# A change to a kernel

A Trainium2 kernel in raw Bass. Each change is traced through the code before it is run; then its result is given, and at the end why.

## The inputs

From the reference program:

~~~python
D_MODEL = 1024
BATCH = 1
SEQ = 256
DEPTH = 2
N_MIXERS = 3
PLE_DIM = 256
D_FF = 4 * D_MODEL
RMS_EPS = 1e-6
SC_WIDTH = 3
ATTN_HEAD_DIM = 128
ATTN_HEADS_PER_GROUP = D_MODEL // ATTN_HEAD_DIM
DILATED_PATTERNS = ((128, 1), (512, 4), (2048, 16))
N_ATTN_GROUPS = len(DILATED_PATTERNS)
ROPE_THETA = 500000.0
ROPE_DIM = ATTN_HEAD_DIM // 4
D_RNN = 1280
N_LRU_BLOCKS = 10
LRU_BLOCK = D_RNN // N_LRU_BLOCKS
LRU_CONV_WIDTH = 4
LRU_C = 8.0
N_LAYERS_A = len(range(0, DEPTH, N_MIXERS))
N_LAYERS_B = len(range(1, DEPTH, N_MIXERS))
N_LAYERS_C = len(range(2, DEPTH, N_MIXERS))
N_A_LAYERS = DEPTH // 2
N_B_LAYERS = DEPTH - N_A_LAYERS
D_FF_2 = 2816
S5_GROUP_CH = 16
S5_GROUPS = D_MODEL // S5_GROUP_CH
S5_STATE = 64
DT_MIN = 0.001
DT_MAX = 0.1
N_HEADS = 16
HEAD_DIM = D_MODEL // N_HEADS
N_KV_HEADS = 4
Q_PER_KV = N_HEADS // N_KV_HEADS
CMP_LEN = 32
CMP_STRIDE = 16
CMP_HIDDEN = 2 * HEAD_DIM
SEL_LEN = 64
SEL_TOPN = 8
WIN = 512
WIN_QB = 128
SEL_QB = 64
N_BRANCH = 3
def setup_inputs(seed=0):
    out = dict(first_inputs(seed))
    for name, value in second_inputs(seed + 1).items():
        if name != "x":
            out[name + "_2"] = value
    return out
def setup_inputs(seed=0):
    import zlib
    import numpy as np
    out = dict(_drawn_inputs(seed))
    spreads = {}
    factors = {'norm_ple': 6.722,
     'ffn1_norm_2': 4.868,
     'mix_norm_2': 6.149,
     'ffn2_norm_2': 5.469,
     's5_a_re_2': 64.0,
     's5_log_dt_2': 2.776,
     's5_b_re_2': 3.462,
     's5_b_im_2': 3.427,
     's5_c_re_2': 3.407,
     's5_c_im_2': 3.342,
     'kv_norm_2': 8.0,
     'k_norm_cmp_2': 34.627,
     'k_norm_slc_2': 8.0,
     'k_norm_win_2': 8.0,
     'cmp_pos_k_2': 8.0,
     'q_norm_2': 8.0,
     'cmp_pos_v_2': 8.0}
    for name, (base, spread) in spreads.items():
        noise = np.random.default_rng([zlib.crc32(name.encode()), seed]).standard_normal(out[name].shape)
        drawn = base * np.exp(spread * noise) if base else spread * noise
        out[name] = __import__('jax').numpy.asarray(drawn.astype(out[name].dtype))
    for name, factor in factors.items():
        out[name] = (out[name] * factor).astype(out[name].dtype)
    return out
~~~

## The kernel

This version passes the check below. Parts that the changes do not touch are left out, as marked.

~~~python
import math
from contextlib import ExitStack
import numpy as np
import concourse.bass as bass
from concourse import mybir
ALU = mybir.AluOpType
ACT = mybir.ActivationFunctionType
AX = mybir.AxisListType
F32 = mybir.dt.float32
F32R = mybir.dt.float32r
BF16 = mybir.dt.bfloat16
I32 = mybir.dt.int32
P = 128
SEQ = 256
D = 1024
KC = D // P
# ... lines 17 to 122 left out
def program(nc, A):
    with ExitStack() as ctx:
# ... lines 125 to 129 left out
        both = [None, None]
        sb("both_offset", [P, 48])
        both[1] = sb("both1", [P, KC, ROW], F32R)
# ... lines 133 to 155 left out
        zero = sb("zero", [P, 512], BF16)
# ... lines 157 to 257 left out
        def sum_bank(n):
            return DB[2] if n in (2, 3) else XB
# ... lines 260 to 280 left out
        psum = ctx.enter_context(nc.psum_tensor("psum", [P, 8, 512], F32))
        DB = [psum[:, b] for b in range(4)]
        U = [psum[:, 4], psum[:, 5]]
        MB = psum[:, 6]
        XB = psum[:, 7]
        U3 = [U[0], U[1], XB]
        q_bank = [U[0], U[1], XB, MB]
# ... lines 288 to 318 left out
        SB_ = [U[0], U[1], MB, XB]
# ... lines 320 to 333 left out
        WO = [U[0], U[1], DB[0], XB]
# ... lines 335 to 340 left out
        def _(sp):
# ... lines 342 to 384 left out
        def _(pe):
            def exact(out, a, b, start, stop):
                (a_hi, a_lo), (b_hi, b_lo) = a, b
                nc.tensor.matmul(out, a_hi, b_hi, start=start, stop=False, skip_group_check=True)
                nc.tensor.matmul(out, a_hi, b_lo, start=False, stop=False, skip_group_check=True)
                return nc.tensor.matmul(out, a_lo, b_hi, start=False, stop=stop, skip_group_check=True)
# ... lines 391 to 396 left out
            PB = [XB, DB[0], DB[1], DB[2]]
# ... lines 398 to 476 left out
            def clear_sums():
                for b in range(4):
                    nc.tensor.matmul(DB[b], zero[:, 0:P], zero[:], start=True, stop=False, skip_group_check=True)
            def keep_warm(n, bank):
                for _ in range(n):
                    nc.tensor.matmul(bank, zero[:, 0:P], zero[:], start=True, stop=True, skip_group_check=True)
            def square_sums(n, first):
# ... lines 484 to 486 left out
                for m in range(first, first + 2):
                    for q in range(2):
                        at = 32 * (2 * (m % 2) + q)
                        last = nc.tensor.matmul(norm_bank(n)[at:at + 32, 0:SEQ], ones[:, 0:32], sq[:, m % 2, q],
                                                start=m < 2, stop=m >= 2, skip_group_check=True)
                    last.then_inc(sem["sq_used"], 1)
            def norm_sum(n):
# ... lines 494 to 496 left out
                for t in range(TT):
                    last = nc.tensor.matmul(norm_bank(n)[:, t:t + 1], ssum[:, 0, t * P:(t + 1) * P], cst("ident4", 1),
                                            start=True, stop=True, skip_group_check=True)
                last.then_inc(sem["sum_ready"], 1)
            def norm_bcast(n):
                pe.wait_ge(sem["diag_ready"], n + 1)
                nc.tensor.matmul(norm_bank(n)[:, SEQ:2 * SEQ], ones[:], diag[:].rearrange("p t q -> p (t q)"),
                                 start=True, stop=True, skip_group_check=True).then_inc(sem["bcast_ready"], 1)
# ... lines 505 to 513 left out
            def table_turn(c):
# ... lines 515 to 518 left out
                for jj in range(JJ):
                    for ri in range(2):
                        at = (2 * (jj % 2) + ri) * P
                        last = nc.tensor.transpose([MB, XB][jj // 2][:, at:at + P],
                                                   ab[b][:, jj, ri].rearrange("p i q -> p (i q)"), ident)
                last.then_inc(sem["tab_turned"], 1)
            def table_kernel(c, scaled):
# ... lines 526 to 530 left out
                for jj in range(JJ):
                    for ri in range(2):
                        last = nc.tensor.matmul(U[1][32 * jj:32 * jj + 32, 0:P], ab[b][:, jj, ri, SL - 1],
                                                qx[:, jj, ri, 0:SL].rearrange("p n q -> p (n q)"),
                                                start=ri == 0, stop=ri == 1, skip_group_check=True)
# ... lines 536 to 560 left out
            def bias_tables():
                pe.wait_ge(sem["misc_landed"], 80)
                pe.wait_ge(sem["rel_ready"], 1)
                nc.tensor.matmul(DB[0][0:NH, 0:NDIST], rel[:], oh[:], start=True, stop=True,
                                 skip_group_check=True).then_inc(sem["bv_done"], 1)
# ... lines 566 to 631 left out
            def fin_sums(m):
                pe.wait_ge(sem["fin_ready"], 1)
                pe.wait_ge(sem["sq_ready"], PAIRS * R_FIN + m + 1)
                if m == 0:
                    nc.tensor.matmul(DB[3][:, 0:2 * TT], zero[:, 0:P], zero[:, 0:2 * TT], start=True, stop=False,
                                     skip_group_check=True)
                for q in range(2):
                    c = 2 * m + q
                    for t in range(TT):
                        last = nc.tensor.matmul(DB[3][:, 2 * t:2 * t + 2], sq[:, m % 2, q, t * P:(t + 1) * P],
                                                fin_w[:, c], start=False, stop=c == KC - 1, skip_group_check=True)
                last.then_inc(sem["sq_used" if m < PAIRS - 1 else "sum_ready"], 1)
            def fin_bcast():
                pe.wait_ge(sem["diag_ready"], R_FIN + 1)
                nc.tensor.matmul(DB[3][:, SEQ:2 * SEQ], ones[:], diag[:].rearrange("p t q -> p (t q)"),
                                 start=True, stop=True, skip_group_check=True)
                nc.tensor.matmul(DB[3][:, 0:SEQ], ones[:], ssum[:, 0],
                                 start=True, stop=True, skip_group_check=True).then_inc(sem["bcast_ready"], 1)
            pe.wait_ge(sem["fill_done"], 4)
            keep_warm(26, XB)
            n = R_IN
            def conv_triple(g0, k, j):
# ... lines 654 to 658 left out
                up_unit(g0 + 2, k, 0, XB)
# ... lines 660 to 663 left out
            up_unit(2, 0, 0, XB, head=lambda: norm_sum(n), mid=lambda: norm_bcast(n))
# ... lines 665 to 682 left out
            def values(hd, side):
# ... lines 684 to 690 left out
                for gr in range(NG):
                    nc.tensor.matmul(DB[2][:, SEQ:SEQ + DH], pt[:, 0, gr * P:(gr + 1) * P], vv[:, 0, gr, dims],
                                     start=gr == 0, stop=gr == NG - 1, skip_group_check=True)
                for b in range(2):
                    for gr in range(NG):
                        last = nc.tensor.matmul(DB[2][:, SEQ + DH:SEQ + 2 * DH], pt[:, 1 + b, gr * P:(gr + 1) * P],
                                                vv[:, b, gr, dims], start=b == 0 and gr == 0,
                                                stop=b == 1 and gr == NG - 1, skip_group_check=True)
# ... lines 699 to 704 left out
            def scores_of(i, side):
# ... lines 706 to 710 left out
                for gr in range(NG):
                    nc.tensor.matmul(DB[0][:, gr * P:(gr + 1) * P], qk[:, side, gr, 0, 0:P], qk[:, side, gr, 1, 0:P],
                                     start=True, stop=True, skip_group_check=True)
                for gr in range(NG):
                    bank = DB[1 + gr // 2][:, (gr % 2) * SEQ:(gr % 2 + 1) * SEQ]
                    last = nc.tensor.matmul(bank, qk[:, side, gr, 0, P:SEQ], qk[:, side, gr, 1, :],
                                            start=True, stop=True, skip_group_check=True)
                last.then_inc(sem["s_done"], 1)
            def attend(i, u):
                a, b = 2 * i, 2 * i + 1
                if u < 0:
                    scores_of(i, 0)
                elif u == 0:
                    scores_of(i, 1)
                    turn(a, 0, 0)
                    turn(a, 0, 1)
                elif u == 1:
                    turn(a, 0, 2)
                elif u == 2:
                    values(a, 0)
                    turn(b, 1, 0)
                elif u == 3:
                    turn(b, 1, 1)
                    turn_out(a)
                elif u == 4:
                    turn(b, 1, 2)
                elif u == 5:
                    values(b, 1)
                elif u == 6:
                    turn_out(b)
            def qkv_units(k, i, first):
                for u in range(9):
                    bank = U3[u % 3]
                    if not first:
                        if u < 3:
                            pe.wait_ge(sem["v_copied"], 3 * i + u - 2)
                        else:
                            pe.wait_ge(sem["swapped"], 6 * i + u - 2)
                    elif u >= 3:
                        pe.wait_ge(sem["swapped"], u - 2)
                    if u < 6:
                        up_unit(g + u, k, XBUF[n], bank, (sem["xl_ready"], XBASE[n], 1) if first and u == 0 else None,
                                (lambda: norm_bcast(n)) if first and u == 1 else None,
                                head=(lambda: norm_sum(n)) if first and u == 1 else None,
                                squares=(n, 2) if first and u == 0 else None)
                    else:
                        token_unit(g + u, k, XBUF[n], bank)
                    pair, at = head_step(i, u)
                    if pair >= 0:
                        attend(pair, at)
            qkv_units(0, 0, True)
            for k in range(0, HEAD_PAIRS - 1):
                qkv_units(3 * k + 3, k + 1, False)
            def out_unit(m):
                pe.wait_ge(sem["lo_ready"], BASE["wo"] + m + 1)
                pe.wait_ge(sem["o_lo"], 2 * m + 2 if m < PAIRS - 1 else 2 * m + 1)
                wh, wl = slot(BASE["wo"] + m)
                done_after = m == PAIRS - 1
                for c, j in ([(c, j) for c in range(2) for j in range(KC)] if done_after else
                             [(c, j) for j in range(KC) for c in range(2)]):
                    if m == 0 and c == 0 and j % 2 == 0:
                        pe.wait_ge(*((sem["masked"], 4 * HEAD_PAIRS) if j == 4 else
                                     (sem["v_copied"], 3 * HEAD_PAIRS - 2 + [0, 1, None, 2][j // 2])))
                    if done_after and c and j == 0:
                        pe.wait_ge(sem["o_lo"], HEADS)
                    cols = slice(c * D + j * P, c * D + (j + 1) * P)
                    last = exact(WO[j // 2][:, (j % 2) * SEQ:(j % 2 + 1) * SEQ], (wh[:, cols], wl[:, cols]),
                                 (x_hi[1][:, 2 * m + c], x_lo[1][:, 2 * m + c]),
                                 m == 0 and c == 0 and j % 2 == 0, done_after and c == 1)
                    if done_after and c and j % 2 and j < KC - 1:
                        last.then_inc(sem["acc_done"], 1)
                last.then_inc(sem["unit_done"], 1)
            for m in range(PAIRS):
                out_unit(m)
                for at in TAIL[m]:
                    attend(HEAD_PAIRS - 1, at)
            mlp(1, R_WO)
            ple(1, R_MLP1)
            ffn(0, R_FIN)
            square_sums(R_FFN0, 0)
            keep_warm(5, XB)
            square_sums(R_FFN0, 2)
            keep_warm(2, XB)
            norm_sum(R_FFN0)
# ... lines 795 to 801 stand in the diff
                pe.wait_ge(table_landed[c % TSLOTS], 16 * (c // TSLOTS + 1))
                pe.wait_ge(sem["u2_dve"], 1)
                for name in ("u2_act", "u2_pool"):
                    pe.wait_ge(sem[name], c // 4 + 1)
                w_ = table[c % TSLOTS][:, T_W:T_T].rearrange("p (j r s) -> p j r s", j=JJ, r=2)
                t_ = table[c % TSLOTS][:, T_T:T_Q].rearrange("p (j s) -> p j s", j=JJ)
                for ri in range(2):
                    for jj in range(JJ):
                        at = (ri * JJ + jj) * SK
                        last = nc.tensor.matmul(SB_[c % 4][:, at:at + SK], w_[:, jj, ri], u2[:, jj, c, :],
                                                start=True, stop=True, skip_group_check=True)
                last.then_inc(sem["bu_done"], 1)
                for jj in range(JJ):
                    nc.tensor.matmul(y_of(c, jj), u2[:, jj, c, :], t_[:, jj],
                                     start=False, stop=False, skip_group_check=True)
            def outputs(c):
                if c < KC - 1:
                    pe.wait_ge(sem["x_ready"], c + 1)
                else:
                    pe.wait_ge(sem["x_last"], 2)
                q_ = table[c % TSLOTS][:, T_Q:T_E].rearrange("p (j r s) -> p j r s", j=JJ, r=2)
                for jj in range(JJ):
                    for ri in range(2):
                        last = nc.tensor.matmul(y_of(c, jj), x5[c % 2][:, ri, jj, 0:SK], q_[:, jj, ri],
                                                start=False, stop=ri == 1, skip_group_check=True)
                last.then_inc(sem["y_done"], 1)
            def turn_y(b):
                pe.wait_ge(sem["gelu_done"], b + 1)
                for r in range(SL):
                    last = nc.tensor.transpose(DB[b][:, r * P:(r + 1) * P], g5[:, r * P:(r + 1) * P], ident)
# ... lines 832 to 844 stand in the diff
            n, g, x = R_FFN1, BASE["kv"], XBUF[R_FFN1]
            def head_sum(count, width):
                pe.wait_ge(sem["k_sq"], count)
                nc.tensor.matmul(sum_bank(count)[:, 0:width], cst("half", P), norm_buffers(count, width)[1],
                                 start=True, stop=True, skip_group_check=True).then_inc(sem["k_sum"], 1)
            def compress(kind):
                pe.wait_ge(sem["blk_ready"], kind + 1)
                pe.wait_ge(sem["cmpw_landed"], 160)
                if kind:
                    pe.wait_ge(sem["hg_ready"], 1)
                for l in range(CL):
                    for half in range(2):
                        rows = slice(half * HD, (half + 1) * HD)
                        part = slice(l % CT * 2 * NWIN, (l % CT + 1) * 2 * NWIN)
                        last = nc.tensor.matmul(DB[half][part, 0:P],
                                                blk[rows, l, :, :].rearrange("p c n -> p (c n)"),
                                                [w1, w1v][kind][rows, l, :],
                                                start=l < CT, stop=l >= CL - CT, skip_group_check=True)
                        if l == CL - 1:
                            last.then_inc(sem["hid_done"], 1)
            def turn_hidden(kind):
                pe.wait_ge(sem["hid_copied"], kind + 1)
                for half in range(2):
                    last = nc.tensor.matmul(DB[0][:, half * 2 * NWIN:(half + 1) * 2 * NWIN], hraw[:, half, :],
                                            cst("ident4", 2 * NWIN), start=True, stop=True, skip_group_check=True)
                last.then_inc(sem["hid_turned"], 1)
            def keys_out():
                pe.wait_ge(sem["hg_ready"], 1)
                for half in range(2):
                    rows = slice(half * HD, (half + 1) * HD)
                    last = nc.tensor.matmul(DB[3][rows, 0:2 * NCMP], w2[:, 0, :], hg[:, half, :, 0:NCMP],
                                            start=True, stop=True, skip_group_check=True)
                last.then_inc(sem["w2_done"], 1)
            def values_out():
                pe.wait_ge(sem["hg_ready"], 2)
                pe.wait_ge(sem["k_scaled"], 3)
                for kh in range(KVH):
                    a, half = kh // 2, kh % 2
                    last = nc.tensor.matmul(DB[3][0:NCMP, 256 + kh * HD:256 + (kh + 1) * HD],
                                            hg[:, half, a, 0:NCMP], w2[:, 1, :],
                                            start=True, stop=True, skip_group_check=True)
                last.then_inc(sem["w2_done"], 1)
            up_unit(g, 0, x, U[0], (sem["xl_ready"], XBASE[n], 1), squares=(n, 0))
            up_unit(g + 1, 0, x, U[1], head=lambda: norm_sum(n), mid=lambda: norm_bcast(n))
            pe.wait_ge(sem["src_ready"], 1)
            up_unit(g + 2, 0, x, U[0])
            pe.wait_ge(sem["src_ready"], 2)
            token_unit(g + 3, 0, x, U[1])
            pe.wait_ge(sem["bv_copied"], 1)
            head_sum(1, 512)
            pe.wait_ge(sem["k_scaled"], 1)
            up_unit(g + 4, 0, x, U[0])
            pe.wait_ge(sem["vs_ready"], 1)
            token_unit(g + 5, 0, x, U[1])
            head_sum(2, 512)
            compress(0)
            pe.wait_ge(sem["vs_ready"], 2)
            pe.wait_ge(sem["k_scaled"], 2)
            between_units = {0: lambda: turn_hidden(0),
                             1: lambda: (keys_out(), compress(1)),
                             2: lambda: (turn_hidden(1), head_sum(3, 2 * NCMP)),
                             3: values_out}
            ffn(2, R_FFN1, normed=False, r="kv", side=between_units)
            n, g, x = R_FFN2, BASE["qg"], XBUF[R_FFN2]
            def gate_chunk(c):
                if c == 0:
                    pe.wait_ge(sem["wg_lo_ready"], 1)
                last = exact(DB[0][0:3 * NH, 0:SEQ], (wg_hi[:, c, :], wg_lo[:, c, :]),
                             (x_hi[x][:, c], x_lo[x][:, c]), c == 0, c == KC - 1)
                if c == KC - 1:
                    last.then_inc(sem["gate_pe"], 1)
            def gate_turn():
                pe.wait_ge(sem["gate_act"], 1)
                for t in range(TT):
                    last = nc.tensor.transpose(DB[0][:, SEQ + t * 64:SEQ + t * 64 + 3 * NH],
                                               gate_raw[:, t * P:(t + 1) * P], ident[0:3 * NH, 0:3 * NH])
                last.then_inc(sem["gate_pe"], 1)
            up_unit(g, 0, x, q_bank[0], (sem["xl_ready"], XBASE[n], 1), None, gate_chunk, squares=(n, 0))
            def q_sums(u):
                pe.wait_ge(sem["k_sq"], 3 + 2 * u + 2)
# ... lines 925 to 927 left out
                for c in range(2):
                    for t in range(TT):
                        last = nc.tensor.matmul(q_total(u)[:, t, 2 * c:2 * c + 2], squares[:, c, t],
                                                cst("half", P)[:, 0:P:HD], start=True, stop=True, skip_group_check=True)
                last.then_inc(sem["k_sum"], 1)
            def n_scores(hd):
# ... lines 934 to 938 left out
                for br in range(2):
                    bank = DB[br]
                    nc.tensor.matmul(bank[:, 0:P], q[:, 0:P], ks[rows, br, a, 0:P], start=True, stop=True,
                                     skip_group_check=True)
                    nc.tensor.matmul(bank[:, P:P + SEQ], q[:, P:SEQ], ks[rows, br, a, :], start=True, stop=True,
                                     skip_group_check=True)
                for t in range(TT):
                    last = nc.tensor.matmul(DB[0][:, 3 * P + t * NCMP:3 * P + (t + 1) * NCMP],
                                            q[:, t * P:(t + 1) * P], kcmp[rows, a, :], start=True, stop=True,
                                            skip_group_check=True)
# ... lines 949 to 960 left out
            def n_values(ch):
                heads = (2 * ch, 2 * ch + 1)
                out = [[XB, MB][ch % 2][b * HD:(b + 1) * HD, 0:SEQ] for b in range(2)]
# ... lines 964 to 967 left out
                for b in range(2):
                    nc.tensor.matmul(out[b], vcmp[:, 2 * (ch // 4) + b, :], ptc[:, b, :], start=True, stop=False,
                                     skip_group_check=True)
                for br in range(2):
                    for b in range(2):
                        nc.tensor.matmul(out[b], vs[:, br, 0, dims[b]], ptn[:, b, br, 0:SEQ], start=False, stop=False,
                                         skip_group_check=True)
                    for b in range(2):
                        last = nc.tensor.matmul(out[b][:, P:SEQ], vs[:, br, 1, dims[b]], ptn[:, b, br, SEQ:SEQ + P],
                                                start=False, stop=br == 1, skip_group_check=True)
# ... lines 978 to 1008 left out
            for step in range(1, NH + 2):
                if step in (2, 3):
                    keep_warm(3, XB)
# ... lines 1012 to 1035 left out
        def _(act):
# ... lines 1037 to 1086 left out
            def mlp(l, r):
# ... lines 1088 to 1109 left out
                def table_states(c):
# ... lines 1111 to 1113 left out
                    for half in range(2):
                        last = copy(st[c % 2][:, T_W + 512 * half:T_W + 512 * half + 512], [MB, XB][half])
# ... lines 1116 to 1484 left out
            def n_high(ch):
                act.wait_ge(sem["n_pv"], 2 * ch + 2)
                copy(x_hi[0][:, ch], [XB, MB][ch % 2][:, 0:SEQ]).then_inc(sem["n_hi"], 1)
# ... lines 1488 to 1520 left out
        def _(pool):
# ... lines 1522 to 1526 left out
            fill(zero[:], 0.0)
# ... lines 1528 to 1738 left out
        def _(dve):
# ... lines 1740 to 1939 left out
            def ple(l, n, r):
                g = BASE[f"ple{l}"]
                at = PAIRS * l
                into, by = [DB[3], U[0], U[1], [DB[3], MB][l]], [XB, DB[0], DB[1], DB[2]]
# ... lines 1944 to 2018 left out
            for _ in range(S5_HALVINGS):
# ... lines 2020 to 2023 left out
            def conv_triple(g0, k, j, first=False):
# ... lines 2025 to 2048 left out
                tt(tc[:], two(XB), rs_b, ALU.mult).then_inc(sem["b_scaled"], 1)
# ... lines 2050 to 2167 left out
                tt(m2[c % 2][:, 1], s_[:, 0], e[:, 2], ALU.mult).then_inc(sem["drive"], 1)
# ... lines 2169 to 2172 left out
                dve.wait_ge(sem["drive"], c + 1)
# ... lines 2174 to 2333 left out
            def n_low(ch):
                dve.wait_ge(sem["n_hi"], ch + 1)
                tt(x_lo[0][:, ch], [XB, MB][ch % 2][:, 0:SEQ], x_hi[0][:, ch].bitcast(F32),
# ... lines 2337 to 2514 left out
~~~

## The check

Each version is built for the chip and then run in the instruction-level simulator with its race detector on. The run must end, and the outputs must be finite and agree with the reference within bounds. A version can fail by a data race, a semaphore race, a deadlock, NaN or inf, wrong values, a read of memory that it has not written, or a refusal by the build. The simulator fills memory that was never written with NaN and refuses most reads of bytes that still belong to an earlier tile. The race detector takes semaphore waits and drains, with what follows from them, as order. Queue order serves between TensorE's matmuls and transposes, except in the row-tile case below; on another engine it does not order a compute instruction's write after an earlier compute instruction's read, whatever the distance. It also counts as data races, when nothing orders them, two engines on one PSUM bank and 32-partition quadrant, reads included; two matmuls from different row tiles of one tiling mode into one bank and quadrant; and two Pool instructions in which different Q7 cores both read or both write the same 16 partitions, the cores being counted from each operand's start partition. A wait on an engine's compute instruction covers its earlier compute instructions. Most reads of SBUF or PSUM bytes last written under another tensor's name are refused, padding included.

## Change 1, to the kernel above

~~~diff
--- before.py
+++ after.py
@@ -795,7 +795,7 @@
             keep_warm(8, XB)
             norm_bcast(R_FFN0)
             clear_sums()
-            keep_warm(18, XB)
+            keep_warm(23, XB)
             def states(c):
                 if c >= 4:
                     pe.wait_ge(sem["drive"], c - 3)
@@ -832,13 +832,17 @@
                 last.then_inc(sem["y_turned"], 1)
             for c in range(3):
                 states(c)
-            keep_warm(4, XB)
+            keep_warm(9, XB)
             for c in range(KC):
+                if c == KC - 1:
+                    for _ in range(8):
+                        nc.tensor.matmul(DB[3], zero[:, 0:P], zero[:], start=False, stop=False, skip_group_check=True)
                 outputs(c)
                 if c + 3 < KC:
                     states(c + 3)
                 if c >= 2 and c % 2 == 0:
                     turn_y(c // 2 - 1)
+            keep_warm(3, XB)
             turn_y(3)
             residual_units("glu", 1, (sem["g_lo"], 0, 1))
             ffn(1, R_GLU)
~~~

### Trace

1. The diff, in order.
   - Hunk 1: the filler count after `clear_sums()` goes from 18 to 23; bank XB (psum 7).
   - Hunk 2a: the filler after `states(0..2)` goes from 4 to 9; bank XB.
   - Hunk 2b: at c = KC-1 = 7, eight matmuls of `zero` by `zero` go into all of DB[3] (psum 3), with `start=False, stop=False`.
   - Hunk 2c: a new `keep_warm(3, XB)` stands between the loop and `turn_y(3)`.
   - No semaphore, buffer or wait is altered.

2. Operands. `zero` is `sb("zero", [P, 512], BF16)`, filled by `fill(zero[:], 0.0)`. The PE has already waited `fill_done` at 4 before `keep_warm(26, XB)`. The shape K=128, M=128, N=512 fp32 is exactly one 2 KiB bank, and `clear_sums` issues the same form. Legal.

3. Hunk 1: does a longer run hit a reader of XB? The preceding `keep_warm(8, XB)` and the old 18 already write this bank at this point. `norm_bcast(R_FFN0)` puts its result in `norm_bank`, whose mapping is left out. `keep_warm(2, XB)` before `norm_sum(R_FFN0)` would have overwritten square sums held in XB, so that bank is another one. Five further matmuls on the same queue meet no new wait or reader.

4. Hunk 2a. `SB_ = [U[0], U[1], MB, XB]`, so states(0), (1) and (2) fill U[0], U[1] and MB. XB holds no state until states(3), issued at c=0 after `outputs(0)`, with `start=True`. Nine fillers therefore overwrite only filler data. Matmuls complete in program order, as the Trainium skill's TensorE page says, so states(3) lands last.

5. Hunk 2b, values: does an accumulate of zeros keep the sums? `clear_sums` wrote DB[3] whole with `start=True`, which sets the written bits of every column and quadrant. Later writes there, in states and outputs, all have `start=False`. By the Trainium skill's PSUM page, a matmul without first_mm adds where the bit is set. Each of the eight adds 0·0 = 0, and the partial sums are unchanged.

6. Is DB[3] the bank for chunk 7 at that moment? `turn_y(b)` writes DB[b] after `gelu_done` reaches b+1, and runs for c = 2, 4, 6 with b = 0, 1, 2. So DB[3] is turned only by `turn_y(3)`, after the loop. JJ is 4, and SB_ columns `(ri * JJ + jj) * SK` fit one bank with SK = 64. Each chunk thus gives 64 output rows, and two chunks fill one bank; `y_of` itself is left out.

7. Does anything read DB[3] while the eight run? They stand before `outputs(7)`, hence before its `y_done`. A reader of the full pair, chunks 6 and 7, needs the eighth `y_done`, and that comes later on the PE queue. The eight touch all partitions, while `outputs(7)` would touch only 64 rows, so a reader taking chunk 6 alone after seven `y_done` would collide. The GELU lines are left out; the printed evidence is one `gelu_done` step per bank and whole-width `g5` transposes, which points to one read per pair. No printed line shows such an early reader.

8. Flags. Chunk 6's rows end with `stop=False` after having been stopped. Is a read of an open group refused? `n_values` writes columns 0:P of `out[b]` only with `stop=False`, and `n_high` reads them all. The last_mm flag has no observable effect on hardware, and `skip_group_check=True` is given.

9. Row tiles: the eight, the states and the outputs all contract over 128 rows, so no two row tiles meet in the bank. Queue order serves.

10. Hunk 2c. XB last held states(3) and states(7); states(7) is issued at c=4. Is its reader finished? The DVE line `tt(m2[c % 2][:, 1], s_[:, 0], e[:, 2], ALU.mult).then_inc(sem["drive"], 1)` closes the reads: `states(c)` uses `drive >= c - 3` as the bank's release. The recurrence follows `dve.wait_ge(sem["drive"], c + 1)`, and `outputs(7)` waits `x_last >= 2` for its result. The three fillers come after that wait on the PE queue, so the read of XB is covered. This also accounts for the eight before `outputs(7)` avoiding XB.

11. After the fillers, `turn_y(3)` writes DB[3] and reads g5, with its wait unchanged. A later PE user of XB follows in queue order. No printed line has another engine reading XB here.

12. Deadlock: no wait or increment is added, and the fillers cannot block. Every count stays as it was.

13. Forecast: no fault is met in the printed code. The riskiest access is the whole-bank write to DB[3] ahead of `outputs(7)`, closed by `last.then_inc(sem["y_done"], 1)` coming after it, and for values by the bits set in `clear_sums`. The small remaining doubt is the unprinted GELU reader.

Verdict before the run: it passes the check (chance of passing: 90 in 100).

### Result

The version passed the check. It also gave the right result on a Trainium2 chip.

## Why change 1 passed

A near version failed with a data race:

~~~text
PsumBankConflict: PSUM bank conflict (core 0): PE WRITE(psum) and the earlier DVE READ(psum) both use PSUM bank 7, partitions 0-31, and nothing orders them: the earlier instruction is DVE instruction #791 and engine PE is only synchronized with DVE instructions through #788.
Prior Instruction I-21165 : DVE TensorTensor out=[dt.float32@sq_set+768:[[1024, 128], [1, 256]]] in=[dt.float32@psum_set+3584:[[4096, 128], [1, 256]], dt.float32@table2_set+3072:[[3584, 128], [1, 256]]] op=AluOpType.mult  update:S[drive]++1
[cut]
~~~

From that version to this one:

~~~diff
--- before.py
+++ after.py
@@ -836,5 +836,6 @@
             for c in range(KC):
                 if c == KC - 1:
-                    keep_warm(8, XB)
+                    for _ in range(8):
+                        nc.tensor.matmul(DB[3], zero[:, 0:P], zero[:], start=False, stop=False, skip_group_check=True)
                 outputs(c)
                 if c + 3 < KC:
~~~

The place most easily broken is the filler just before `outputs(7)`. It must keep the PE busy without entering a bank that another engine is still reading. Chunk 7's state sums lie in `SB_[7 % 4]`, which is XB, psum bank 7. The DVE reads them, and at that point the PE has waited on nothing that covers this reader: the last `drive` wait is in `states(7)`, `pe.wait_ge(sem["drive"], c - 3)`, that is 4.

The near version had `keep_warm(8, XB)` there. Its message names a PE write and a DVE read of bank 7; the DVE instruction multiplies out of `psum_set+3584`, which is 7 × 512, and updates `drive`. PE is synchronized with DVE only through #788, the reader is #791. The deciding rule is the checker's, shown by the message: two engines on one bank and quadrant need an order.

This version writes `DB[3]` instead, with `start=False`. The PSUM page's rule then keeps the values: `clear_sums` wrote the whole bank with `start=True`, which sets the bits, so zero products add zero. The later `keep_warm(3, XB)` stands after `outputs(7)`, whose `pe.wait_ge(sem["x_last"], 2)` likely orders it behind that read; the passing run bears this out.

The trace in hindsight. The forecast was right. Steps 5 and 10 decided it: step 5 for the sums in DB[3], step 10 for XB, where it also saw why the eight avoid that bank; the near version's message confirms that hazard. Step 7 is sound on order: the eight come before chunk 7's `y_done`. Its doubt about an early reader of DB[3] rested on the left-out GELU lines; the pass settles it for the simulator. Steps 3 and 6 rested on the left-out `norm_bank` and `y_of`, and step 10 on the left-out `x_last` increments.

To carry over. When warm-up matmuls are added, list which engine still reads the chosen bank and which PE wait already covers that read; for a bank holding open sums, check that zeros are added with `start=False` onto bits set earlier.
